# A change to a kernel

A Trainium2 kernel in raw Bass. Each change is traced through the code before it is run; then its result is given, and at the end why.

## The inputs

From the reference program:

~~~python
D_MODEL = 1024
BATCH = 1
SEQ = 128
DEPTH = 1
DEC_BATCH = 1
DEC_SEQ = 256
PAST_LEN = 128
GRID_W = 64
N_HEADS_A = 8
HEAD_DIM_A = 64
D_ATT = N_HEADS_A * HEAD_DIM_A
KH_MAX = 8
KW = 16
Q_BLOCK = 128
D_RNN = 512
N_RG_BLOCKS = 8
RG_BLOCK = D_RNN // N_RG_BLOCKS
CONV_W = 4
CONV_PAD = (2, 1)
RG_C = 8.0
N_EXPERTS = 64
TOP_K = 8
N_GROUPS = 8
TOPK_GROUP = 4
D_EXPERT = 256
D_SHARED = 256
ROUTED_SCALE = 2.5
N_MOD = 6
EPS = 1e-6
NEG = -1e30
D_IN = 3 * D_ATT + 2 * D_RNN + 2 * D_MODEL
SPLITS = (D_ATT, 2 * D_ATT, 3 * D_ATT, 3 * D_ATT + D_RNN, 3 * D_ATT + 2 * D_RNN, 3 * D_ATT + 2 * D_RNN + D_MODEL)
kernel_name = "hybrid_natten_rglru_moe_diffusion_step"
~~~

The reference program's inputs, by name, type and shape:

~~~text
x_prompt: float32 [1, 128, 1024]
x_sample: float32 [1, 256, 1024]
cache_k: float32 [1, 1, 128, 8, 64]
cache_v: float32 [1, 1, 128, 8, 64]
state_h_fwd: float32 [1, 1, 512]
state_h_bwd: float32 [1, 1, 512]
c: float32 [1, 1024]
c_ctx: float32 [1024]
norm1_g: float32 [1, 1024]
norm2_g: float32 [1, 1024]
final_g: float32 [1024]
w_ada: float32 [1, 1024, 6144]
b_ada: float32 [1, 6144]
w_in: float32 [1, 1024, 4608]
rpb: float32 [1, 8, 15, 31]
conv_w: float32 [1, 4, 512]
conv_b: float32 [1, 512]
rg_wa: float32 [1, 2, 8, 64, 64]
rg_ba: float32 [1, 2, 512]
rg_wx: float32 [1, 2, 8, 64, 64]
rg_bx: float32 [1, 2, 512]
rg_lam: float32 [1, 2, 512]
w_pa: float32 [1, 512, 1024]
w_pb: float32 [1, 512, 1024]
w_out: float32 [1, 1024, 1024]
w_router: float32 [1, 1024, 64]
b_router: float32 [1, 64]
w_gate_e: float32 [1, 64, 1024, 256]
w_up_e: float32 [1, 64, 1024, 256]
w_down_e: float32 [1, 64, 256, 1024]
w_gate_s: float32 [1, 1024, 256]
w_up_s: float32 [1, 1024, 256]
w_down_s: float32 [1, 256, 1024]
~~~

## The kernel

This version passes the check below. Parts that the changes do not touch are left out, as marked.

~~~python
from contextlib import ExitStack
import concourse.bass as bass
from concourse import mybir
F32 = mybir.dt.float32
BF16 = mybir.dt.bfloat16
I32 = mybir.dt.int32
F32R = mybir.dt.float32r
ALU = mybir.AluOpType
ACT = mybir.ActivationFunctionType
AX = mybir.AxisListType.X
P = 128
D = 1024
KD = D // P
# ... lines 14 to 18 left out
GW = 64
KH, KW = 8, 16
DRNN = 512
CT = DRNN // P
NE, TOPK, NG = 64, 8, 8
GE = NE // NG
# ... lines 25 to 29 left out
CAP = P
HALF = P // 2
# ... lines 32 to 44 left out
NSIDE, NLATE = 2 * FIRST_BLK, 2 * LATER_BLK
# ... lines 46 to 57 left out
LOWEST = -3.0e38
CH = 256
# ... lines 60 to 66 stand in the diff
                norm1_g, norm2_g, final_g, w_ada, b_ada, w_in, rpb, conv_w, conv_b,
                rg_wa, rg_ba, rg_wx, rg_bx, rg_lam, w_pa, w_pb, w_out,
# ... lines 69 to 71 left out
    with ctx:
        KB = 1024
        arena = ctx.enter_context(nc.sbuf_tensor("arena", [P, 207 * 256 + 200], F32))
        base = 16512
        def at(name, shape, kb, dt=F32):
            return nc.alloc_sbuf_tensor_at(name, shape, dt, offset=int(base + kb * KB))
        def sem(name):
            return ctx.enter_context(nc.semaphore(name))
        bank = [ctx.enter_context(nc.psum_tensor(f"bank{i}", [P, 512], F32)) for i in range(8)]
        x_sb = at("x_sb", [P, TT, D], 0)
        gate_ffn = at("gate_ffn", [P, 2, D], 24)
# ... lines 83 to 85 left out
        def little(name, shape, dt=F32, size=4):
            n = 1
            for s in shape[1:]:
                n *= s
            t = at(name, shape, place[0], dt)
            place[0] += ((n * size + 31) // 32 * 32) / KB
            assert place[0] <= limit[0], name
            return t
# ... lines 94 to 101 stand in the diff
        g2_sb = little("g2_sb", [P, KD])
        mod_t = little("mod_t", [P, 6, KD, 2])
# ... lines 104 to 131 left out
        EX = 44
        SLOTS, HIGHS = 4, 2
        chunk_raw = ([at(f"chunk_raw{i}", [P, 2048], EX + 8 * i) for i in range(SLOTS)]
# ... lines 135 to 159 left out
        gate_mix = at("gate_mix", [P, 2, D], 12)
# ... lines 161 to 167 left out
        oa_t = at("oa_t", [P, 4, NTOK], EX + 147.5)
        oa_lo = at("oa_lo", [P, 4, NTOK], EX + 147.5, F32R)
# ... lines 170 to 177 stand in the diff
        col_mask = at("col_mask", [P, GW], 22.5)
        xg = [at(f"xg{i}", [P, D], 12 + 4 * i) for i in range(2)]
# ... lines 180 to 239 left out
        fill = little("fill", [P, NSIDE])
        seq_expert = at("seq_expert", [1, NSEQ], EX + 162.5, I32)
        ffn = [at(f"ffn{t}", [P, D], EX + 4 * t) for t in range(TT)]
        squared = [at(f"squared{t}", [P, D], EX + 24 + 4 * t) for t in range(TT)]
        place_r = at("place_r", [P, NTOK], EX + 112, F32R)
        tok_no = at("tok_no", [P, NTOK], EX + 113.5)
        y_hi = at("y_hi", [P, D], EX + 116, F32R)
        y_lo = at("y_lo", [P, D], EX + 120, F32R)
# ... lines 248 to 253 stand in the diff
        chunks = [("ada", i) for i in range(8)] + [("in", j) for j in in_order[:4]] + pair(0) + [("in", j) for j in in_order[4:6]]
        for j in range(1, 8):
# ... lines 256 to 258 left out
        slot, ring_next = [], 2
        for kind, i in chunks:
# ... lines 261 to 266 left out
        number = {c: n for n, c in enumerate(chunks)}
        project_of = [(j, m) for j in in_order for m in range({4: 1, 5: TT}.get(j, 2))]
        VALUE_BANK = (2, 3, 1)
        through = {j: n + 1 for n, (j, m) in enumerate(project_of)}
        NPROJ, FIRST_G = len(project_of), through[5]
        used = [{"ada": ("ada_mm", i + 1), "in": ("w_mm", through.get(i, 0) if kind == "in" else 0),
                 "pa": ("merge_mm", 8 * i + 4), "pb": ("merge_mm", 8 * i + 8), "out": ("out_mm", 3 * (i + 1))}[kind] for kind, i in chunks]
        splits = [n for n, (kind, i) in enumerate(chunks) if kind != "ada" and (kind, i) != ("in", in_order[0])]
        split_no = {n: j for j, n in enumerate(splits)}
        arrival, so_far = [], [0] * (SLOTS + 2)
        for n, (kind, i) in enumerate(chunks):
            so_far[slot[n]] += 16
# ... lines 279 to 297 stand in the diff
        gu_ready = [sem(f"gu_ready{i}") for i in range(RING)]
        dn_ready = [sem(f"dn_ready{i}") for i in range(RING)]
# ... lines 300 to 302 left out
            def go(ins):
                count[0] += 1
                ins.then_inc(s, 1)
                eng.wait_ge(s, count[0])
# ... lines 307 to 330 left out
        def sides_at(u, first):
            cut = WIDE if kind_of(u, first) == "M" else HALF
# ... lines 333 to 335 left out
        def col_of(u, first):
# ... lines 337 to 345 stand in the diff
        assert EPG % RING == 0
# ... lines 347 to 385 left out
        def _(sp):
            def load_weights(n):
                kind, i = chunks[n]
                dst, loaded = chunk_raw[slot[n]], chunk_loaded[slot[n]]
                if before_in_slot[n] is not None:
# ... lines 391 to 405 stand in the diff
                                 w_in[0].rearrange("(p k) n -> p k n", k=KD)[:, 4 * (i - 4):4 * (i - 4) + 4, at_c:at_c + DATT]).then_inc(loaded, 16)
                elif kind == "in":
                    sp.dma_start(by_k, w_in[0].rearrange("(p k) n -> p k n", k=KD)[:, :, cols]).then_inc(loaded, 16)
                elif kind in ("pa", "pb"):
                    w = w_pa if kind == "pa" else w_pb
                    sp.dma_start(dst[:, :].rearrange("p (k n) -> p k n", k=4),
                                 w[0].rearrange("(k p) n -> p k n", p=P)[:, :, 512 * i:512 * i + 512]).then_inc(loaded, 16)
                else:
                    at_k, at_c = 4 * (i % 2), 512 * (i // 2)
                    sp.dma_start(dst[:, :].rearrange("p (k n) -> p k n", k=4),
                                 w_out[0].rearrange("(k p) n -> p k n", p=P)[:, at_k:at_k + 4, at_c:at_c + 512]).then_inc(loaded, 16)
# ... lines 417 to 485 left out
        def _(pool):
            go = link(pool, S["pool_step"])
            go(pool.memset(ident[:, :], 0.0))
            pool.affine_select(out=ident[:, :], in_=ident[:, :], compare_op=ALU.not_equal, fill=1.0, base=0,
                               pattern=[[-1, P]], channel_multiplier=1).then_inc(S["ident_made"], 1)
# ... lines 491 to 502 left out
            for r in range(2):
                rows = slice(GW * r, GW * r + GW)
                low = col_mask[rows, 0:GW - KW]
                go(pool.affine_select(out=low, in_=low, compare_op=ALU.is_ge, fill=-BIG, base=KW // 2,
                                      pattern=[[1, GW - KW]], channel_multiplier=-1))
                high = col_mask[rows, KW:GW]
                ins = pool.affine_select(out=high, in_=high, compare_op=ALU.is_ge, fill=-BIG, base=KW // 2 - 1 - KW,
                                         pattern=[[-1, GW - KW]], channel_multiplier=1)
                ins.then_inc(S["mask_made"], 1)
            pool.wait_ge(S["mask_made"], 2)
            pool.memset(xr_pad[:, :, 0:2], 0.0).then_inc(S["zero_filled"], 1)
            pool.memset(xr_pad[:, :, NCTX + 2:LAT0 + 2], 0.0).then_inc(S["zero_filled"], 1)
            pool.memset(xr_pad[:, :, RC + 2:RC + 3], 0.0).then_inc(S["zero_filled"], 1)
            pool.wait_ge(S["consts"], 3)
            for t in range(TT):
# ... lines 518 to 530 stand in the diff
                pool.dma_start(vec_rows[at_row:at_row + n, :], ap.rearrange("a (t p) -> (a t) p", p=P)).then_inc(S["vec_loaded"], 16)
                at_row += n
            pool.wait_ge(S["rpb_loaded"], 7 * 16)
            go(pool.tensor_copy(rpb_rep[:, :, :], rpb_pad[:, :].unsqueeze(1).to_broadcast([7 * H, 8, P])))
            pool.wait_ge(S["zero_filled"], 3)
# ... lines 536 to 549 left out
            for kind, sides in enumerate((1, 2)):
                for back in range(2):
                    by_place = rank_of[:, 2 * kind + back, :].rearrange("p (h a e j) -> p h a e j", h=2, a=2, j=4)
                    step, behind = (-sides if back else sides), (2 if kind and back else 1)
                    for h in range(2):
# ... lines 555 to 558 left out
                            go(count(at_h[:, 0, 0:7, j], [[step, 7]], start + 7 * sides * j))
# ... lines 560 to 573 stand in the diff
            for back in range(2):
# ... lines 575 to 581 left out
            go(pool.affine_select(out=order_f[:, :], in_=order_f[:, :], compare_op=ALU.is_gt, fill=0.0, base=0,
                                  pattern=[[1, P]], channel_multiplier=-1))
            go(pool.affine_select(out=order_f[:, :], in_=order_f[:, :], compare_op=ALU.not_equal, fill=MARK, base=0,
                                  pattern=[[-1, P]], channel_multiplier=1))
            pool.tensor_copy(order_b[:, :], order_f[:, :]).then_inc(S["tables_made"], 1)
# ... lines 587 to 594 left out
            pool.tensor_tensor(key_col_bias[:, :], key_col_bias[:, :], fixed_col[:, :], ALU.add).then_inc(S["tables_made"], 1)
# ... lines 596 to 618 left out
            caps(shift[:, :], float).then_inc(S["tables_made"], 1)
# ... lines 620 to 662 left out
        def _(act):
# ... lines 664 to 667 left out
            act.dma_start(b_t[:, :, :], b_ada[0].rearrange("(i p k) -> p i k", i=6, k=KD)).then_inc(S["cond_loaded"], 16)
            def squares(n, junk, signal):
                for t in range(TT):
                    if n == 0:
                        act.wait_ge(rows_loaded[t], 16)
                    else:
                        act.wait_ge(S["out_done"], TT + t + 1)
                    act.activation(junk[:, t, :], x_sb[:, t, :], ACT.Square,
                                   accum_out=sumsq[:, n, t:t + 1]).then_inc(signal, 1)
            squares(0, xhat, S["squares_summed"])
# ... lines 678 to 686 stand in the diff
                for k in range(4 * half, 4 * half + 4):
                    ins = act.activation(h_t[:, k, 0:P], bank[k // 4][:, (k % 4) * P:(k % 4 + 1) * P], ACT.Identity,
                                         scale=scale1[:, k, 0:1], bias=mod_t[:, 0, k, 0:1])
                ins.then_inc(S["h_ctx"], 1)
            for half in range(2):
# ... lines 692 to 694 left out
                act.activation(h_hi[:, ks, :], h_t[:, ks, :], ACT.Copy).then_inc(S["h_high"], 1)
# ... lines 696 to 702 left out
            def evacuate(n):
# ... lines 704 to 707 left out
                    act.sem_inc(S["w_evac"], 1)
# ... lines 709 to 725 left out
                else:
                    ins = act.activation(gb[:, 2 * (j - 14) + m, :], src[:, 0:NTOK], ACT.Tanh, scale=0.5)
                ins.then_inc(S["w_evac"], 1)
            def split_after(i):
                split_high(act, number[("in", in_order[i + 2])])
            def grow(n, dst, by):
# ... lines 732 to 742 stand in the diff
            for n in range(4, 6):
                evacuate(n)
            split_after(2)
            act.wait_ge(S["decay_ready"], 1)
            for n in range(16):
                kind, d, t = n // 8, n // CT % 2, n % CT
                act.wait_ge(S["gates_mm"], n + 1)
# ... lines 750 to 779 left out
            act.wait_ge(S["ckt_mm"], 1)
            act.activation(ck_t[:, :, :].rearrange("p m s -> p (m s)"), bank[0][:, :], ACT.Copy).then_inc(S["ckt_evac"], 1)
            act.wait_ge(S["kn_mm"], 1)
            act.activation(k_new[:, :], bank[1][:, :], ACT.Copy).then_inc(S["kn_evac"], 1)
            evacuate(16)
            split_after(8)
# ... lines 786 to 792 stand in the diff
            act.dma_start(new_k[0, 0].rearrange("s h d -> s (h d)"), k_new[:, :]).then_inc(S["kv_stored"], 16)
            act.dma_start(new_v[0, 0].rearrange("s h d -> s (h d)"), v_sb[:, 0, :]).then_inc(S["kv_stored"], 16)
# ... lines 795 to 844 left out
            act.activation(h_last_rows[:, :], bank[6][0:8, 0:P], ACT.Copy).then_inc(S["hl_copied"], 1)
# ... lines 846 to 848 left out
            act.wait_ge(S["merge_done"], KD)
            act.dma_start(final_g_sb[:, :], final_g.rearrange("(a n) -> a n", a=1).to_broadcast([P, D])).then_inc(S["late_loaded"], 16)
            act.dma_start(router_b[:, :], b_router[0:1, :].to_broadcast([P, NE])).then_inc(S["late_loaded"], 16)
            act.dma_start(w_router_sb[:, :, :], w_router[0].rearrange("(p k) n -> p k n", k=KD)).then_inc(S["router_loaded"], 16)
# ... lines 853 to 859 stand in the diff
                               accum_out=sumsq[:, 1, t:t + 1]).then_inc(S["squares_summed"], 1)
            act.wait_ge(S["scale2_ready"], 1)
            for t in range(TT):
# ... lines 863 to 867 left out
                ins.then_inc(S["h2_act"], 1)
# ... lines 869 to 901 left out
            def rows_out(i, col, done, outs=(5, 6)):
                act.wait_ge(S["dn_half"], i + 1)
                act.wait_ge(S["idx_ready"], i + 1)
                for half in range(2):
                    if half:
                        act.wait_ge(S["dn_used"], done)
                    act.activation(y_hi[:, half * 512:half * 512 + 512], bank[outs[half]][:, :], ACT.Copy,
                                   scale=slot_gate[:, col:col + 1]).then_inc(S["y_ready" if half else "y_half"], 1)
            def block_turn(b, first, last=False):
                for u in range(BPG0 if first else BPG):
# ... lines 912 to 921 left out
                    if first and u == 1:
# ... lines 923 to 930 stand in the diff
                shared_out(n)
# ... lines 932 to 936 left out
            for t in range(TT):
                act.wait_ge(S["x2_ready"], t + 1)
# ... lines 939 to 945 left out
        def _(pe):
# ... lines 947 to 954 left out
            pe.wait_ge(S["ident_made"], 1)
            for t in range(TT):
                pe.wait_ge(S["xhat1"], t + 1)
                for k in range(KD):
                    dst = bank[k // 4][:, (k % 4) * P:(k % 4 + 1) * P] if t == 0 else \
# ... lines 960 to 1009 stand in the diff
                j, m = project_of[n]
                if n >= 2 and ks[0] == 0:
                    pe.wait_ge(S["w_evac"], n - 1)
                out = bank[2 + n % 2]
                if j == in_order[0]:
                    c = number[("in", j)]
                    if n == 0:
                        pe.wait_ge(chunk_loaded[slot[c]], arrival[c])
# ... lines 1018 to 1035 left out
                else:
# ... lines 1037 to 1039 left out
                    for k in ks:
                        mm = three_products(out[:, 0:NTOK], [a[:, k * CH + m * P:k * CH + (m + 1) * P] for a in w],
# ... lines 1042 to 1050 stand in the diff
                kind, d, t = n // 8, n // CT % 2, n % CT
                if n >= 4:
                    pe.wait_ge(S["gates_tanh"], n - 3)
                pe.matmul(bank[(0, 1, 4, 5)[n % 4]][:, 0:RC], block_w[:, d, kind, t, :], xc[:, t, :],
# ... lines 1055 to 1075 stand in the diff
                mm = pe.transpose(bank[0][:, m * P:(m + 1) * P], ck_raw[:, m * P:(m + 1) * P], ident[:, :])
            mm.then_inc(S["ckt_mm"], 1)
            pe.wait_ge(S["w_evac"], 16)
            for m in range(4):
# ... lines 1080 to 1096 stand in the diff
                    pe.wait_ge(S["exp_done"], 2 * s)
                of = lambda e: q_t[half_rows(e), q, t * P:(t + 1) * P]
# ... lines 1099 to 1308 left out
            def gate_up(u, b, first):
# ... lines 1310 to 1312 left out
                for k in range(KD):
                    for x in experts:
                        wide = gu[slot_of(x, first)][:, :].rearrange("p (g k n) -> p g k n", g=2, n=FE)
                        for at_x in tiles_of(x, u, first):
                            cols = slice(k * CAP + at_x.start, k * CAP + at_x.stop)
# ... lines 1318 to 1321 left out
            def down(u, b, first, outs=(bank[5], bank[6])):
# ... lines 1323 to 1329 left out
                for half in range(2):
                    for k in range(2):
                        for x in experts:
                            wc = slice(k * D + 512 * half, k * D + 512 * half + 512)
                            for at_x in tiles_of(x, u, first):
                                cols = slice(k * CAP + at_x.start, k * CAP + at_x.stop)
# ... lines 1336 to 1364 left out
            def place_ending(b):
# ... lines 1366 to 1393 left out
                for t, half, out in outs[0:3]:
                    product(out, t, y_lo, half, stop=True, matrix=place_end[1]).then_inc(S["place_mm"], 1)
                pe.wait_ge(S["y_low"], 2 * i + 4)
                for t, half, out in outs[3:6]:
                    product(out, t, y_lo, half, stop=True, matrix=place_end[1]).then_inc(S["place_mm"], 1)
            def block_turn(b, first, last=False):
                for u in range(BPG0 if first else BPG):
                    i = block_no(b, u, first)
                    after_place = not first or u >= 2
                    pe.wait_ge(S["x_first"], i + 1)
# ... lines 1404 to 1416 stand in the diff
                        down(u - 1, b, first)
                    elif not first:
                        down(BPG - 1, b - 1, False)
                    pe.wait_ge(S["act_ready"], i + 1)
                    for k in range(2):
                        mm = pe.transpose(bank[4][:, k * P:(k + 1) * P], act_sb[:, k:FE:2], ident[:, :])
                    mm.then_inc(S["at_mm"], 1)
# ... lines 1424 to 1437 stand in the diff
                    place_ending(b)
# ... lines 1439 to 1455 left out
        def _(dve):
            go = link(dve, S["dve_step"])
            CW, CB, BA, BX, LAM, H0 = 0, 16, 20, 28, 36, 44
            def normalise(n, t, dst, signal):
                dve.tensor_scalar(dst[:, t, :], x_sb[:, t, :], rstd[:, n, t:t + 1], None, ALU.mult).then_inc(signal, 1)
# ... lines 1461 to 1485 stand in the diff
            dve.wait_ge(S["xt1"], TT)
            for k in range(KD):
                ins = dve.tensor_scalar(h_t[:, k, P:NTOK], bank[2 + k // 2][:, (k % 2) * 2 * P:(k % 2 + 1) * 2 * P],
                                        scale1[:, k, 1:2], mod_t[:, 0, k, 1:2], ALU.mult, ALU.add)
# ... lines 1490 to 1496 left out
            dve.tensor_copy(vec_t[:, :], bank[7][:, 0:NVEC]).then_inc(S["vec_copied"], 1)
# ... lines 1498 to 1514 left out
            go(dve.scalar_tensor_tensor(softplus[:, :], neg_lam[:, :], 0.0, softplus[:, :], ALU.max, ALU.add))
            go(dve.tensor_scalar(decay2[:, :], softplus[:, :], -RG_C, None, ALU.mult))
            dve.tensor_scalar(decay[:, :], softplus[:, :], -RG_C / 2, None, ALU.mult).then_inc(S["decay_ready"], 1)
            for t in range(CT):
# ... lines 1519 to 1537 stand in the diff
                go(dve.tensor_tensor(gate_e[:, d, :, :], gate_e[:, d, :, :], gate_i[:, d, :, :], ALU.mult))
            def scan(d):
                dve.wait_ge(S["a_done"], 8)
                for t in range(CT):
                    for lo, hi, init in ((0, NCTX, 0.0), (LAT0, RC, vec_t[:, H0 + CT * d + t:H0 + CT * d + t + 1])):
# ... lines 1543 to 1554 stand in the diff
            dve.wait_ge(S["gelu_done"], 1)
            for lo, hi, at_tok in ((0, NCTX, 0), (LAT0, RC, NCTX)):
                dst = ob_t[:, :, at_tok:at_tok + hi - lo]
# ... lines 1558 to 1566 stand in the diff
                if s:
# ... lines 1568 to 1599 left out
                    dve.tensor_tensor(ob_lo[:, :, :], ob_t[:, :, :], ob_hi[:, :, :].bitcast(F32), ALU.subtract).then_inc(S["ob_split"], 1)
# ... lines 1601 to 1603 left out
                    dve.tensor_tensor(oa_lo[:, q, :], oa_t[:, q, :], oa_hi[:, q, :].bitcast(F32), ALU.subtract).then_inc(S["oa_ready"], 1)
# ... lines 1605 to 1618 left out
                    dve.scalar_tensor_tensor(g, g, 1.0, bank[m][:, 0:NTOK], ALU.add, ALU.mult).then_inc(S["merge_gated"], 1)
# ... lines 1620 to 1623 left out
                    dve.scalar_tensor_tensor(g, g, 1.0, bank[4 + m][:, 0:NTOK], ALU.add, ALU.mult).then_inc(S["merge_gated"], 1)
                    dve.wait_ge(S["merge_gated"], 8 * i + m + 5)
                    at_m = 4 * i + m
                    dve.tensor_tensor(merged[:, at_m, :], ga[:, at_m, :], gb[:, at_m, :], ALU.add).then_inc(S["merge_done"], 1)
# ... lines 1628 to 1633 left out
            def scale_rows(t):
                cond = int(t > 0)
                dve.wait_ge(S["xt2"], 2 * t + 1)
                for k in range(4):
                    ins = dve.tensor_scalar(h2_t[:, k, t * P:(t + 1) * P], bank[4 + 2 * t % 4][:, k * P:(k + 1) * P],
                                            scale2[:, k, cond:cond + 1], mod_t[:, 3, k, cond:cond + 1], ALU.mult, ALU.add)
                ins.then_inc(S["h2_ready"], 1)
# ... lines 1641 to 1647 stand in the diff
                cols = slice(512 * half, 512 * half + 512)
                dve.wait_ge(S["out_mm"], TT * (2 * half + 1) + t + 1)
                go(dve.tensor_tensor(gated[:, n % 2, :], bank[t if half == 0 else (3, 0, 1)[t]][:, :], gate_mix[:, int(t > 0), cols], ALU.mult))
                dve.tensor_tensor(x_sb[:, t, cols], x_sb[:, t, cols], gated[:, n % 2, :], ALU.add).then_inc(S["out_done"], 1)
                if n == TT - 1:
                    split_low(dve, number[("out", 3)])
                    dve.wait_ge(S["mod_copied"], 4)
# ... lines 1655 to 1681 left out
            spread = lambda ap: ap.rearrange("p t g -> p (t g)").unsqueeze(2).to_broadcast([P, TT * NG, GE])
# ... lines 1683 to 1711 left out
            def select(i, u, first=False):
                kind, at_u = kind_of(u, first), onehot[u % 2]
# ... lines 1714 to 1784 left out
                dve.tensor_copy(x_t[:, 512:1024], bank[1][:, :]).then_inc(S["x_second"], 1)
# ... lines 1786 to 1831 left out
            def block_turn(b, first, last=False):
                for u in range(BPG0 if first else BPG):
# ... lines 1834 to 1842 left out
                    dve.tensor_tensor(act_sb[:, :], silu_sb[:, :], bank[2 + u % 2][:, FE:2 * FE],
                                      ALU.mult).then_inc(S["act_ready"], 1)
                    if not ending:
                        x_copy(i + 1)
# ... lines 1847 to 1853 stand in the diff
                    dve.wait_ge(S["at_mm"], i + 1)
                    dve.tensor_copy(a_t[:, :], bank[4][:, 0:FE]).then_inc(S["a_ready"], 1)
# ... lines 1856 to 1865 left out
                if last:
                    for half in range(2):
                        place_low(i, col_of(BPG - 1, False), half, (3, 7))
# ... lines 1869 to 1875 stand in the diff
            def matrix_into(dst, col):
                dve.tensor_scalar(dst[:, :], tok_no[:, :], slot_val[:, col:col + 1], float(EMPTY),
                                  ALU.subtract, ALU.is_equal).then_inc(S["place_made"], 1)
# ... lines 1879 to 1882 left out
            def place_low(i, col, half, outs=(5, 6)):
                cols = slice(512 * half, 512 * half + 512)
                dve.wait_ge(S["y_ready" if half else "y_half"], i + 1)
                dve.scalar_tensor_tensor(y_lo[:, cols], bank[outs[half]][:, :], slot_gate[:, col:col + 1],
                                         y_hi[:, cols].bitcast(F32), ALU.mult, ALU.subtract).then_inc(S["y_low"], 1)
            def place_sums(i, u, lo, hi):
                for n, (t, half, out) in list(enumerate(place_outs(u)))[lo:hi]:
                    cols = slice(512 * half, 512 * half + 512)
                    dve.wait_ge(S["place_mm"], 6 * i + (n + 1))
                    dve.tensor_tensor(ffn_acc[t][:, cols], ffn_acc[t][:, cols], out[:, :], ALU.add).then_inc(S["place_out"], 1)
# ... lines 1893 to 1900 left out
                    dve.tensor_tensor(x_sb[:, t, :], x_sb[:, t, :], ffn[t][:, :], ALU.add).then_inc(S["x2_ready"], 1)
# ... lines 1902 to 1932 left out
~~~

## The check

Each version is built for the chip and then run in the instruction-level simulator with its race detector on. The run must end, and the outputs must be finite and agree with the reference within bounds. A version can fail by a data race, a semaphore race, a deadlock, NaN or inf, wrong values, a read of memory that it has not written, or a refusal by the build. The simulator fills memory that was never written with NaN and refuses most reads of bytes that still belong to an earlier tile.

## Change 1, to the kernel above

~~~diff
--- before.py
+++ after.py
@@ -60,7 +60,8 @@
 QW = 32
 NQ = P // QW
 MODS = (0, 1, 3, 4, 2, 5)
-NADA = 4 * len(MODS)
+NMOD = len(MODS) // 2
+NADA = KD * NMOD
 NPAIR = H // 2
 NSTEP = 3 * NPAIR
 def hybrid_step(nc, x_prompt, x_sample, cache_k, cache_v, state_f, state_b, c, c_ctx,
@@ -94,8 +95,6 @@
         ident = little("ident", [P, P])
         cond_raw = little("cond_raw", [P, 2, KD])
         cond_t = little("cond_t", [P, KD, QW])
-        pick = little("pick", [P, 2, P])
-        fold = little("fold", [P, 2])
         fold_junk = little("fold_junk", [P, 1])
         b_t = little("b_t", [P, 6, KD])
         g1_sb = little("g1_sb", [P, KD])
@@ -170,8 +169,9 @@
         ob_lo = at("ob_lo", [P, CT, NTOK], EX + 141.4375, F32R)
         oa_hi = at("oa_hi", [P, 4, NTOK], EX + 105.125, F32R)
         ob_hi = at("ob_hi", [P, CT, NTOK], EX + 111.25, F32R)
-        m_late = at("m_late", [P, D], 28)
-        m_row = [at(f"m_row{i}", [P, D], EX + 155.5 + 4 * i) for i in range(2)]
+        m_row = [at(f"m_row{i}", [P, 512], EX + 155.5 + 2 * i) for i in range(2)]
+        gate_rows = at("gate_rows", [P, 512], EX + 159.5)
+        bias_rows = at("bias_rows", [P, 512], EX + 161.5)
         block_w = at("block_w", [P, 2, 2, CT, P], 12)
         k_new = at("k_new", [P, DATT], 20)
         rpb_pad = at("rpb_pad", [7 * H, P], 22)
@@ -248,6 +248,7 @@
         place_end = [place_r, at("place_end", [P, NTOK], 16, F32R)]
         ffn_acc = [at(f"ffn_acc{t}", [P, D], EX + 48 + 4 * t) for t in range(TT)]
         rpb_dram = nc.dram_tensor("rpb_dram", (7 * H, GW * P), F32, kind="Internal").ap()
+        gate_dram = nc.dram_tensor("gate_dram", (2, 2 * D), F32, kind="Internal").ap()
         h2_dram = nc.dram_tensor("h2_dram", (NTOK, D), F32, kind="Internal").ap()
         in_order = (6, 7, 0, 1, 8, 9, 2, 3, 4, 5) + tuple(range(10, 18))
         pair = lambda j: [("ada", 8 + 2 * j), ("ada", 9 + 2 * j)]
@@ -279,19 +280,19 @@
             arrival.append(so_far[slot[n]])
         S = {n: sem(n) for n in """cond_loaded vec_loaded cache_loaded bias_loaded block_loaded
             late_loaded router_loaded rpb_loaded
-            pool_step ident_made pick_made zero_filled consts mask_made tables_made
+            pool_step ident_made zero_filled consts mask_made tables_made
             squares_summed rstd_made norm_made xhat1 xt1 xhat2 xt2
             cond_silu chunk_high chunk_ready ada_mm ada_row m_spread mod_copied h_ctx h_made h_high h_ready scale1_ready vec_mm vec_copied soft_step
-            decay_ready w_mm w_evac ckt_mm ckt_evac kn_mm kn_evac kv_stored rpb_stored row_biased
+            decay_ready w_mm w_evac ckt_mm ckt_evac kn_mm kn_evac kv_stored rpb_stored row_biased gate_stored gate_loaded
             s_mm max_ready exp_done p_ready pt_mm pt_evac o_mm o_evac
             conv_done gates_mm gates_tanh e2_done e2_capped root_done a_done gelu_done ob_ready
             hl_ready hl_mm hl_copied hl_stored
-            oa_high ob_high oa_ready ob_split merged_high merged_ready h2_act merge_mm merge_gated merge_done bc_mm bc_evac out_mm out_done h2_ready h2r_mm h2r_evac h2_stored
+            oa_high ob_high oa_ready ob_split merged_high merged_ready h2_act merge_mm merge_gated merge_done out_mm out_done h2_ready h2r_mm h2r_evac h2_stored
             scale2_ready router_mm score_done chosen_ready rank_mm passes_ready tables_ready
             gates_made sides_mm sides_evac picks_made sorted_mm gu_used dn_used
             sh_mm sh_silu sh_act sh_at_mm sh_at shd_mm shd_evac shared_loaded shared_dn_loaded early_mm
             dve_step pool_turn sp_turn num_step onehot_ready idx_mm idx_ready xgt_mm x_first x_second silu_done act_ready
-            at_mm a_ready y_ready x2_ready y_done out_stored late_row dn_half y_half y_low place_made place_mm place_out""".split()}
+            at_mm a_ready y_ready x2_ready y_done out_stored dn_half y_half y_low place_made place_mm place_out""".split()}
         chunk_loaded = [sem(f"chunk_loaded{i}") for i in range(SLOTS + 2)]
         gathered = [sem(f"gathered{i}") for i in range(2)]
         rows_loaded = [sem(f"rows_loaded{t}") for t in range(TT)]
@@ -337,9 +338,6 @@
             return (u - AHEAD) % UN if first else u % UN
         SHARED_BANK = (2, 3, 5)
         SHARED_OUT = (6, 3, 5)
-        SPREAD_TURN = 0
-        def spread_bank(n):
-            return bank[(2 + (SPREAD_TURN + 1) % 2, 0, 1, 4)[n]]
         FIRST_LOADS = [turns[True][u][0] for u in range(FIXED)]
         SLOT0 = [(0, 3, 1, 4, 2)[x % RING] for x in range(EPG0)]
         SLOT = [(0, 3, 1, 4, 2)[(EPG0 + x) % RING] for x in range(EPG)]
@@ -391,15 +389,10 @@
                     sp.wait_ge(S[used[before_in_slot[n]][0]], used[before_in_slot[n]][1])
                 cols = slice(i * CH, (i + 1) * CH)
                 by_k = dst[:, :].rearrange("p (k n) -> p k n", k=KD)
-                if kind == "ada" and i < 8:
-                    a, c = divmod(i, 4)
-                    sp.dma_start(dst[:, :].rearrange("p (k n) -> p k n", k=2),
-                                 w_ada[0].rearrange("(p k) n -> p k n", k=KD)[:, 2 * c:2 * c + 2, D * MODS[a]:D * MODS[a] + D]).then_inc(loaded, 16)
-                elif kind == "ada":
-                    a, h, r = i // 4, i // 2 % 2, i % 2
-                    at_c = D * MODS[a] + 512 * h
-                    sp.dma_start(dst[:, :].rearrange("p (k n) -> p k n", k=NQ),
-                                 w_ada[0].rearrange("(p k) n -> p k n", k=KD)[:, NQ * r:NQ * r + NQ, at_c:at_c + 512]).then_inc(loaded, 16)
+                if kind == "ada":
+                    m, k = MODS[2 * (i // KD):2 * (i // KD) + 2], i % KD
+                    sp.dma_start(dst[:, :].rearrange("p (m n) -> p m n", m=2),
+                                 w_ada[0].rearrange("(p k) (m n) -> p k m n", k=KD, n=D)[:, k, m[0]:m[1] + 1:m[1] - m[0], :]).then_inc(loaded, 16)
                 elif kind == "in" and i in (4, 5):
                     at_c = 2 * DATT
                     sp.dma_start(dst[:, :].rearrange("p (k n) -> p k n", k=4),
@@ -518,13 +511,7 @@
                 pool.wait_ge(S["squares_summed"], t + 1)
                 go(pool.tensor_scalar(rstd[:, 0, t:t + 1], sumsq[:, 0, t:t + 1], 1.0 / D, EPS, ALU.mult, ALU.add))
                 pool.tensor_tensor(rstd[:, 0, t:t + 1], rstd[:, 0, t:t + 1], minus_half[:, 0:1], ALU.pow).then_inc(S["rstd_made"], 1)
-            go(pool.memset(fold[:, :], 0.0))
-            for q in range(NQ):
-                go(pool.affine_select(out=fold[:, :], in_=fold[:, :], compare_op=ALU.not_equal, fill=1.0, base=-QW * q,
-                                      pattern=[[-1, 2]], channel_multiplier=1))
-            go(pool.affine_select(out=fold[:, :], in_=fold[:, :], compare_op=ALU.not_equal, fill=1.0, base=-2,
-                                  pattern=[[0, 2]], channel_multiplier=1))
-            pool.tensor_copy(pick[:, :, :], fold[:, :].unsqueeze(2).to_broadcast([P, 2, P])).then_inc(S["pick_made"], 1)
+            pool.memset(bias_rows[:, :], 0.0).then_inc(S["zero_filled"], 1)
             at_row = 0
             for ap, n in ((conv_w[0], 16), (conv_b, 4), (rg_ba[0], 8), (rg_bx[0], 8), (rg_lam[0], 8),
                           (state_f[0], 4), (state_b[0], 4)):
@@ -560,14 +547,21 @@
                         go(count(at_h[:, :, 7, :], [[32 * sides, 2], [8 * sides, 4]], 7 * (behind + 1) * sides + n))
                         for j in range(4 - behind, 4):
                             go(pool.memset(at_h[:, 1, 7, j:j + 1], float((HALF - 4 + j) * sides + n)))
-            for a in range(4, 6):
-                pool.wait_ge(S["ada_row"], 2 * a + 2)
-                if a == 5:
-                    pool.wait_ge(S["row_biased"], 16)
-                pool.dma_start(m_row[a % 2][2:3, :], b_ada[0:1, D * MODS[a]:D * MODS[a] + D]).then_inc(S["row_biased"], 16)
+            pool.wait_ge(S["zero_filled"], 7)
+            for n, m in enumerate(MODS[4:]):
+                for c in range(2):
+                    pool.dma_start(bias_rows[HALF * n + c:HALF * n + HALF:QW, :],
+                                   b_ada[0:1, D * m:D * m + D].rearrange("a (h n) -> (a h) n", h=2)).then_inc(S["row_biased"], 16)
+            pool.wait_ge(S["ada_row"], NMOD + 1)
+            for c in range(2):
+                pool.dma_start(gate_dram[c:c + 1, :].rearrange("a (q n) -> (a q) n", q=NQ), gate_rows[c:P:QW, :]).then_inc(S["gate_stored"], 16)
+            pool.wait_ge(S["gate_stored"], 32)
+            pool.wait_ge(S["gates_mm"], 16)
+            def spread_rows(dst, n):
+                pool.dma_start(dst[:, :, :], gate_dram[:, D * n:D * n + D].unsqueeze(0).to_broadcast([P, 2, D])).then_inc(S["gate_loaded"], 16)
+            spread_rows(gate_mix, 0)
             pool.wait_ge(S["w_mm"], NPROJ)
-            pool.wait_ge(S["row_biased"], 32)
-            pool.tensor_copy(m_late[:, :], m_row[1][:, :]).then_inc(S["late_row"], 1)
+            spread_rows(gate_ffn, 1)
             pool.wait_ge(S["merge_done"], KD)
             pool.wait_ge(S["merge_mm"], 2 * KD)
             pool.memset(ones_b[:, :], 1.0).then_inc(S["tables_made"], 1)
@@ -678,9 +672,8 @@
             act.wait_ge(S["cond_loaded"], 80)
             act.wait_ge(S["zero_filled"], 1)
             act.activation(cond_t[:, :, 0:2].rearrange("p k c -> p c k"), cond_raw[:, :, :], ACT.Silu).then_inc(S["cond_silu"], 1)
-            for a in range(2):
-                act.wait_ge(S["ada_mm"], 4 * a + 4)
-                act.activation(m_row[a % 2][:, 512:1024], bank[7][:, :], ACT.Copy).then_inc(S["ada_row"], 1)
+            act.wait_ge(S["ada_mm"], KD)
+            act.activation(m_row[0][:, 256:512], bank[6][:, 256:512], ACT.Copy).then_inc(S["ada_row"], 1)
             act.wait_ge(S["scale1_ready"], 1)
             act.wait_ge(S["xt1"], TT)
             for half in range(2):
@@ -732,11 +725,6 @@
                 for t in range(CT * (n % 2), CT * (n % 2) + CT):
                     act.activation(dst[:, t // CT, t % CT, :], gate_r[:, t // CT, t % CT, :], ACT.Exp, scale=by[:, t:t + 1],
                                    bias=by[:, t:t + 1]).then_inc(S["e2_done" if dst is gate_e else "a_done"], 1)
-            def spread_copy(i, dst, scale):
-                for n in range(4):
-                    act.wait_ge(S["bc_mm"], 8 if i and n == 2 else 4 * i + n + 1)
-                    act.activation(dst[:, n // 2, 512 * (n % 2):512 * (n % 2) + 512], (spread_bank(n) if i else bank[4 + n % 2])[:, :],
-                                   ACT.Copy, scale=scale).then_inc(S["bc_evac"], 1)
             for n in range(4):
                 evacuate(n)
             split_after(1)
@@ -786,7 +774,6 @@
             for n in range(17, 20):
                 evacuate(n)
             split_after(9)
-            spread_copy(0, gate_mix, 0.5)
             act.activation(fold_junk[:, :], quarter[:, 0:1], ACT.Exp)
             act.wait_ge(S["kn_evac"], 1)
             act.wait_ge(S["w_evac"], FIRST_G)
@@ -853,7 +840,7 @@
             for n in range(number[("out", 2)], number[("out", 3)] + 1):
                 split_high(act, n)
             act.activation(fold_junk[:, :], quarter[:, 0:1], ACT.Sigmoid)
-            act.wait_ge(S["late_row"], 1)
+            act.wait_ge(S["gate_stored"], 32)
             for t in range(TT):
                 act.wait_ge(S["out_done"], TT + t + 1)
                 act.activation(xhat2[:, t, :], x_sb[:, t, :], ACT.Square, scale=D ** -0.5,
@@ -923,8 +910,6 @@
                         act.wait_ge(S["num_step"], 6)
                     if not (first and u == 0):
                         rows_out(i - 1, col_of(u - 1, first), experts[0] if first else b * EPG + (EXPERTS_AHEAD + experts[0]))
-                    if first and u == SPREAD_TURN:
-                        spread_copy(1, gate_ffn, 1.0)
             x_copy(0)
             shared_silu(2)
             for n in range(2 * TT):
@@ -960,50 +945,31 @@
                         bank[2 + k // 2][:, (k % 2) * 2 * P + (t - 1) * P:(k % 2) * 2 * P + t * P]
                     mm = pe.transpose(dst, xhat[:, t, k:D:KD], ident[:, :])
                 mm.then_inc(S["xt1"], 1)
-            def modulate(a, h):
-                for r in range(2):
-                    n = number[("ada", 4 * a + 2 * h + r)]
-                    pe.wait_ge(chunk_loaded[slot[n]], arrival[n])
-                    if n == 0:
-                        pe.wait_ge(S["cond_silu"], 1)
-                    if r == 0 and a:
-                        if a < 5:
-                            pe.wait_ge(S["mod_copied"], a)
-                        else:
-                            pe.wait_ge(S["ada_row"], 2 * a - 1 + h)
-                        if a == 2:
-                            pe.wait_ge(S["vec_copied"], 1)
-                    for q in range(NQ):
-                        mm = pe.matmul(bank[6 + h][q * QW:(q + 1) * QW, :], cond_t[:, r * NQ + q, :],
-                                       chunk_raw[slot[n]][:, q * 512:q * 512 + 512], start=(r == 0), stop=(r == 1))
-                    mm.then_inc(S["ada_mm"], 1)
-            def turn_rows(a):
-                pe.wait_ge(S["ada_row"], 2 * a + 2)
-                for k in range(KD):
-                    mm = pe.transpose(bank[6 + k // 4][:, (k % 4) * P:(k % 4 + 1) * P], m_row[a % 2][:, k:D:KD], ident[:, :])
+            def modulate(i):
+                n, (m, k) = number[("ada", i)], divmod(i, KD)
+                pe.wait_ge(chunk_loaded[slot[n]], arrival[n])
+                if i == 0:
+                    pe.wait_ge(S["cond_silu"], 1)
+                elif i == KD:
+                    pe.wait_ge(S["mod_copied"], 2)
+                for q in range(NQ):
+                    cols = chunk_raw[slot[n]][:, q // 2 * D:q // 2 * D + D]
+                    if m < 2:
+                        mm = pe.matmul(bank[6][q * QW:(q + 1) * QW, :].rearrange("p (k n) -> p k n", k=4), cond_t[:, k, :],
+                                       cols.rearrange("p (n k) -> p k n", k=KD)[:, 4 * (q % 2):4 * (q % 2) + 4, :],
+                                       start=(k == 0), stop=(k == KD - 1))
+                    else:
+                        mm = pe.matmul(bank[7][q * QW:(q + 1) * QW, :], cond_t[:, k, :],
+                                       cols[:, 512 * (q % 2):512 * (q % 2) + 512], start=(k == 0), stop=(k == KD - 1))
+                mm.then_inc(S["ada_mm"], 1)
+            def turn_rows(m):
+                pe.wait_ge(S["ada_row"], m + 2)
+                for j in range(4):
+                    mm = pe.transpose(bank[6][:, j * P:(j + 1) * P], m_row[m][:, j * P:(j + 1) * P], ident[:, :])
                 mm.then_inc(S["m_spread"], 1)
-            def spread(n, out, row):
-                pe.matmul(out[:, :], pick[:, n // 2, :], row[:, 512 * (n % 2):512 * (n % 2) + 512],
-                          start=True, stop=True).then_inc(S["bc_mm"], 1)
-            def modulate_first(a):
-                for c in range(4):
-                    n = number[("ada", 4 * a + c)]
-                    pe.wait_ge(chunk_loaded[slot[n]], arrival[n])
-                    if n == 0:
-                        pe.wait_ge(S["cond_silu"], 1)
-                    if c == 0 and a:
-                        pe.wait_ge(S["mod_copied"], a)
-                    for h in range(2):
-                        for j in range(2):
-                            q = 2 * ((c + h) % 2) + j
-                            at_w = j * D + 512 * h
-                            mm = pe.matmul(bank[6 + h][q * QW:(q + 1) * QW, :], cond_t[:, 2 * c + j, :],
-                                           chunk_raw[slot[n]][:, at_w:at_w + 512], start=(c < 2), stop=(c >= 2))
-                    mm.then_inc(S["ada_mm"], 1)
-            for a in range(2):
-                modulate_first(a)
-                turn_rows(a)
-            pe.wait_ge(S["mod_copied"], 2)
+            for i in range(KD):
+                modulate(i)
+            turn_rows(0)
             pe.wait_ge(S["vec_loaded"], 7 * 16)
             pe.transpose(bank[7][:, 0:NVEC], vec_rows[:, :], ident[0:NVEC, 0:NVEC]).then_inc(S["vec_mm"], 1)
             def project(n, ks=range(KD)):
@@ -1042,9 +1008,12 @@
                                             [a[:, k, :] for a in (h_hi, h_lo)], k == 0, k == KD - 1)
                 if k == KD - 1:
                     mm.then_inc(S["w_mm"], 1)
+            def later(j):
+                for i in (KD + 2 * j, KD + 2 * j + 1):
+                    modulate(i)
             for n in range(6):
                 project(n)
-            modulate(2, 0)
+            later(0)
             pe.wait_ge(S["block_loaded"], 8 * 16)
             pe.wait_ge(S["conv_done"], 1)
             for n in range(16):
@@ -1055,21 +1024,20 @@
                           start=True, stop=True).then_inc(S["gates_mm"], 1)
             project(6)
             project(7)
-            modulate(2, 1)
+            later(1)
             project(8)
-            turn_rows(2)
             project(9)
-            modulate(3, 0)
+            later(2)
             project(10)
             project(11)
-            modulate(3, 1)
+            later(3)
             project(12)
-            turn_rows(3)
+            turn_rows(1)
             project(13)
-            modulate(4, 0)
+            later(4)
             project(14)
             project(15)
-            modulate(4, 1)
+            later(5)
             pe.wait_ge(S["gates_tanh"], 16)
             pe.wait_ge(S["cache_loaded"], 32)
             for m in range(4):
@@ -1080,17 +1048,11 @@
                 mm = pe.transpose(bank[1][:, m * P:(m + 1) * P], k_t[:, m, 0:NCTX], ident[:, :])
             mm.then_inc(S["kn_mm"], 1)
             project(16)
-            modulate(5, 0)
+            later(6)
             for n in range(17, 20):
                 project(n)
-            modulate(5, 1)
-            pe.wait_ge(S["pick_made"], 1)
-            pe.wait_ge(S["row_biased"], 16)
-            for n in range(4):
-                if n >= 2:
-                    pe.wait_ge(S["bc_evac"], n - 1)
-                spread(n, bank[4 + n % 2], m_row[0])
-            pe.wait_ge(S["ada_row"], NADA // 2)
+            later(7)
+            pe.wait_ge(S["ada_row"], NMOD + 1)
             def scores(s):
                 q, t = unit(s)
                 if s:
@@ -1404,13 +1366,9 @@
                     pe.wait_ge(S["x_second"], i + 1)
                     if after_place:
                         pe.wait_ge(S["place_out"], 6 * i - 11)
-                    if first and u == SPREAD_TURN + 1:
-                        pe.wait_ge(S["bc_evac"], 5)
                     gate_up(u, b, first)
                     if after_place:
                         pe.wait_ge(S["place_out"], 6 * i - 6)
-                    if first and u == SPREAD_TURN + 1:
-                        pe.wait_ge(S["bc_evac"], 8)
                     if not last or u + 1 < BPG:
                         turn_tokens(i + 1, u + 1, first)
                     if u:
@@ -1424,14 +1382,8 @@
                     if not last or u + 3 < BPG:
                         pe.wait_ge(S["idx_ready"], i + 3)
                         block_rows(i + 3, u + 3)
-                    if first and u == SPREAD_TURN:
+                    if first and u == 0:
                         pe.wait_ge(S["shd_evac"], 2 * TT)
-                        pe.wait_ge(S["late_row"], 1)
-                        pe.wait_ge(S["x_first"], i + 2)
-                        pe.wait_ge(S["x_second"], i + 2)
-                        pe.wait_ge(S["a_ready"], i + 1)
-                        for n in range(4):
-                            spread(n, spread_bank(n), m_late)
                     if not (first and u == 0) and not (last and u == BPG - 1):
                         place(i - 1, u)
                 if last:
@@ -1461,25 +1413,29 @@
             for t in range(TT):
                 dve.wait_ge(S["rstd_made"], t + 1)
                 normalise(0, t, xhat, S["xhat1"])
-            def row(a, h):
-                dve.wait_ge(S["ada_mm"], 4 * a + 2 * h + 2)
-                dve.tensor_copy(m_row[a % 2][:, 512 * h:512 * h + 512], bank[6 + h][:, :]).then_inc(S["ada_row"], 1)
-            def mod_sum(a):
-                at_mod = mod_t[:, MODS[a], :, :]
-                dve.wait_ge(S["m_spread"], a + 1)
-                for half in range(2):
-                    go(dve.tensor_reduce(at_mod[:, 4 * half:4 * half + 4, :],
-                                         bank[6 + half][:, :].rearrange("p (k q c) -> p k c q", k=4, q=NQ)[:, :, 0:2, :], AX, ALU.add))
-                dve.tensor_tensor(at_mod, at_mod, b_t[:, MODS[a], :].unsqueeze(2).to_broadcast([P, KD, 2]),
-                                  ALU.add).then_inc(S["mod_copied"], 1)
+            def modulations(m):
+                dve.wait_ge(S["m_spread"], m + 1)
+                by_half = bank[6][:, :].rearrange("p (j a h c) -> p a h j c", j=4, a=2, h=2)
+                for a in range(2):
+                    i = MODS[2 * m + a]
+                    dve.tensor_tensor(mod_t[:, i, :, :].rearrange("p (h j) c -> p h j c", h=2), by_half[:, a, :, :, 0:2],
+                                      b_t[:, i, :].rearrange("p (h j) -> p h j", h=2).unsqueeze(3).to_broadcast([P, 2, 4, 2]),
+                                      ALU.add).then_inc(S["mod_copied"], 1)
+            def later_row():
+                dve.wait_ge(S["ada_mm"], 2 * KD)
+                dve.tensor_copy(m_row[1][:, :], bank[6][:, :]).then_inc(S["ada_row"], 1)
+            def gates_in_rows():
+                dve.wait_ge(S["ada_mm"], NADA)
+                dve.wait_ge(S["row_biased"], 64)
+                go(dve.tensor_tensor(gate_rows[:, :], bank[7][:, :], bias_rows[:, :], ALU.add))
+                dve.tensor_scalar(gate_rows[0:HALF, :], gate_rows[0:HALF, :], 0.5, None, ALU.mult).then_inc(S["ada_row"], 1)
             def scales(dst, i, g):
                 go(dve.scalar_tensor_tensor(dst[:, :, :], mod_t[:, i, :, :], 1.0,
                                             g[:, :].unsqueeze(2).to_broadcast([P, KD, 2]), ALU.add, ALU.mult))
             dve.wait_ge(S["cond_loaded"], 80)
-            for a in range(2):
-                dve.wait_ge(S["ada_mm"], 4 * a + 4)
-                row(a, 0)
-                mod_sum(a)
+            dve.wait_ge(S["ada_mm"], KD)
+            dve.tensor_copy(m_row[0][:, 0:256], bank[6][:, 0:256]).then_inc(S["ada_row"], 1)
+            modulations(0)
             dve.wait_ge(S["mod_copied"], 2)
             scales(scale1, 1, g1_sb)
             dve.engine_nop().then_inc(S["scale1_ready"], 1)
@@ -1519,19 +1475,15 @@
                 convolve(t)
             dve.engine_nop().then_inc(S["conv_done"], 1)
             low(3)
-            row(2, 0)
             low(4)
             dve.wait_ge(S["gates_tanh"], 16)
             for d in range(2):
                 go(dve.scalar_tensor_tensor(gate_i[:, d, :, :], gate_i[:, d, :, :], 1.0, xc[:, :, :], ALU.add, ALU.mult))
-            row(2, 1)
             low(5)
-            mod_sum(2)
             dve.wait_ge(S["e2_done"], 8)
             dve.tensor_scalar(gate_e[:, :, :, :], gate_e[:, :, :, :], 1.0, None, ALU.min).then_inc(S["e2_capped"], 1)
-            row(3, 0)
             low(6)
-            row(3, 1)
+            later_row()
             low(7)
             dve.wait_ge(S["root_done"], 1)
             for d in range(2):
@@ -1543,12 +1495,10 @@
                         cut = slice(lo, hi) if d == 0 else slice(hi - 1, lo - 1 if lo else None, -1)
                         go(dve.tensor_tensor_scan(gate_i[:, d, t, cut], gate_r[:, d, t, cut], gate_e[:, d, t, cut],
                                                   init, ALU.mult, ALU.add))
-            mod_sum(3)
+            modulations(1)
             scan(0)
-            row(4, 0)
             low(8)
             scan(1)
-            row(4, 1)
             low(9)
             go(dve.tensor_copy(h_last[:, 0:CT], gate_i[:, 0, :, NCTX - 1]))
             dve.tensor_copy(h_last[:, CT:2 * CT], gate_i[:, 1, :, 0]).then_inc(S["hl_ready"], 1)
@@ -1558,9 +1508,8 @@
                 go(dve.tensor_tensor(dst, gate_i[:, 0, :, lo:hi], gate_i[:, 1, :, lo:hi], ALU.add))
                 go(dve.tensor_tensor(dst, dst, yg[:, :, at_tok:at_tok + hi - lo], ALU.mult))
             dve.engine_nop().then_inc(S["ob_ready"], 1)
-            row(5, 0)
             low(10)
-            row(5, 1)
+            gates_in_rows()
             low(11)
             split_next = 12
             for s in range(NSTEP + 1):
@@ -1641,7 +1590,7 @@
             def normalise2(t):
                 dve.wait_ge(S["rstd_made"], TT + t + 1)
                 normalise(1, t, xhat2, S["xhat2"])
-            dve.wait_ge(S["bc_evac"], 4)
+            dve.wait_ge(S["gate_loaded"], 16)
             split_low(dve, number[("out", 2)])
             for n in range(2 * TT):
                 half, t = divmod(n, TT)
@@ -1847,7 +1796,7 @@
                     placing = not (first and u == 0)
                     if placing:
                         if first and u == 1:
-                            dve.wait_ge(S["zero_filled"], 7)
+                            dve.wait_ge(S["zero_filled"], 8)
                         if not ending:
                             place_matrix(u - 1, first)
                         place_low(i - 1, col_of(u - 1, first), 0)
@@ -1869,7 +1818,7 @@
                     ending_sums(i)
             def sums_in(i):
                 dve.wait_ge(S["place_out"], 6 * i - 6)
-                dve.wait_ge(S["bc_evac"], 8)
+                dve.wait_ge(S["gate_loaded"], 32)
                 for t in range(TT):
                     go(dve.tensor_tensor(ffn_acc[t][:, :], ffn_acc[t][:, :], gate_ffn[:, int(t > 0), :], ALU.mult))
                     go(dve.tensor_tensor(x_sb[:, t, :], x_sb[:, t, :], ffn_acc[t][:, :], ALU.add))
~~~

### Trace

1. Hunks in order.
 - Constants: NMOD = 3, NADA = 24.
 - `pick` and `fold` go.
 - `m_row` shrinks to two [P,512] tiles. `gate_rows`, `bias_rows` and the DRAM tensor `gate_dram` are new. `m_late` goes.
 - Semaphores: `pick_made`, `bc_mm`, `bc_evac` and `late_row` go; `gate_stored` and `gate_loaded` are added.
 - sp: one layout for all "ada" chunks.
 - pool: a memset of `bias_rows`, four bias DMAs, two stores to `gate_dram`, two broadcast loads into `gate_mix` and `gate_ffn`.
 - act: one copy from bank 6; `spread_copy` goes; a wait becomes `gate_stored` 32.
 - pe: `modulate(i)`, `turn_rows(m)`, `later(j)`; the spreads and their waits go.
 - dve: `modulations`, `later_row`, `gates_in_rows`; waits on `gate_loaded` 16 and 32; `zero_filled` 7 becomes 8.

2. Chunk layout. For i = 0, m = (0,1), k = 0, slice 0:2:1. For i = 15, m = (3,4), k = 7. For i = 23, m = (2,5), slice 2:6:3 gives 2 and 5. Each fills 2 × 1024 = 2048 columns of the slot. `pair(j)` for j = 0..7 names chunks 8..23, so 24 in all. `used` expects `ada_mm` i + 1, and each `modulate` increments once. The eight `later(j)` calls stand where the eight half-modulates stood, so the ring order is kept.

3. Arithmetic of the first two groups. Quadrant q takes modulation q // 2 and half q % 2; the moving view is `p (n k) -> p k n`, so output column j·128 + n holds d = 8n + 4(q%2) + j. After the four transposes, bank 6 holds at partition n the columns j·128 + 64a + 32h + c. `by_half` splits as (j a h c), and the target is k = 4h + j. These agree. The sources have three free dims, which the Trainium skill's 3-D tensor_tensor pattern holds. `start=(k == 0)` acts per bank and quadrant, by the skill's PSUM page, so the four quadrants do not disturb one another.

4. Counts on `ada_row`: act 1 and dve 1 give 2, which `turn_rows(0)` awaits; `later_row` gives 3, which `turn_rows(1)` awaits; `gates_in_rows` gives 4 = NMOD + 1. `mod_copied` rises by 2 per `modulations`, so the waits of 2 and 4 hold. `later_row` needs `ada_mm` 16, as `row(3, 1)` did at the same place; `gates_in_rows` needs 24, as `row(5, 1)` did.

5. Is bank 7 overwritten while vectors are still read? The wait on `vec_copied` is gone, and `modulate(16)` in `later(4)` is the first new writer. PE earlier waits on `conv_done`, which dve raises after the copy with `vec_copied`; convolution follows that copy in dve's order. Bank 6 is guarded by `mod_copied` 2 at i = 8, and by `ada_row` 3 before the second turn. Closed.

6. Gate rows. Rows c and c + 32 hold modulation 2, rows c + 64 and c + 96 modulation 5. `bias_rows[HALF*n + c : HALF*n + HALF : QW]` names those same rows. The 0.5 falls on rows 0..63, the mix gate, as the old scale did. `gate_rows[c:P:QW]` writes four rows of 512 into row c of `gate_dram`, so columns 0..1023 are the mix gate. Both stores are awaited at 32 before the loads. `row_biased` is awaited at its total, 4 × 16 = 64.

7. `zero_filled`. Pool's wait for 7 must cover the memset of `bias_rows`, and dve's final count becomes 8. Three `xr_pad` fills are printed; other fills lie in left-out lines, so whether six come before the new one cannot be counted. The old 7 plus one is consistent with 8.

8. Space. `bias_rows` ends at EX + 163.5 = 207.5 KB, the end of the old second `m_row`. `gate_rows` is read until `gate_stored` 32, which act awaits before the `xhat2` squares. `block_w` occupies 12..20, as `gate_mix` does; the wait on `gates_mm` 16 covers its readers. `gate_ffn` is 24..32, and its load waits for `w_mm` NPROJ. What lies at 24..28 before that is left out; the old `m_late` used only 28..32 at that moment.

9. `gate_loaded`. Pool issues `spread_rows(gate_mix, 0)` with +16, then waits only for `w_mm` NPROJ, then issues `spread_rows(gate_ffn, 1)` with +16 on the same semaphore. dve waits `gate_loaded` 16 before reading `gate_mix`, and 32 much later. Can the second load's increments satisfy the wait for 16? The Trainium skill's DMA page says a DMA counts with up to sixteen independent +1 writes, and that with two DMAs in flight on one semaphore a wait for 16 can pass before the first has landed.

10. Does anything force the first load to finish before the second is issued? `w_mm` comes from PE's projections, which depend on chunk loads and evacuations; no printed line of PE, act or pool awaits `gate_loaded`. dve's own wait for 16 stands after the merges, past the projections, so it does not hold the second load back. Say 10 engines of the first load and 6 of the second have posted: the value is 16 and dve reads a `gate_mix` lacking some partitions.

11. Could the shared pool queue order them? The skill states that two DMAs through one queue are not ordered in completion. The old code, by contrast, put `pool.wait_ge(S["row_biased"], 16)` between its two loads on one semaphore while PE waited for 16. No such wait stands between the two loads here. The wait on 32 counts both in full and is sound.

12. The modulation arithmetic and the counts of `ada_mm`, `ada_row` and `mod_copied` hold. The `zero_filled` count and the earlier contents of 24..28 rest on unseen lines. The fault met on the printed lines is the wait for `gate_loaded` 16, which increments of two unordered DMAs can meet. With a race detector on, that is expected as a semaphore race, ahead of any damage to values.

Verdict before the run: it fails with a semaphore race (chance of passing: 13 in 100).

### Result

The version failed with a data race.

~~~text
PsumBankConflict: PSUM bank conflict (core 0): Activation READ(bank6) and the earlier DVE READ(bank6) both use PSUM bank 6, partitions 0-31, and nothing orders them: the earlier instruction is DVE instruction #4 and engine Activation is only synchronized with DVE instructions through #3.
Prior Instruction I-7032 : DVE TensorCopy wait:S[ada_mm]>=8 out=[dt.float32@m_row0_135_set:[[512, 128], [1, 256]]] in=[dt.float32@bank6_set:[[512, 128], [1, 256]]]  update:S[ada_row]++1
Current Instruction I-1687 : ACT Activation wait:S[ada_mm]>=8 out=[dt.float32@m_row0_135_set+256:[[512, 128], [1, 256]]] in=[dt.float32@bank6_set+256:[[512, 128], [1, 256]], 0, 1, 0] func=ActivationFunctionType.Copy  update:S[ada_row]++1
~~~

## Trying a fix

The message sets ACT's read of `bank6` columns 256 to 511 (I-1687) against DVE's read of columns 0 to 255 (I-7032). Both wait only for `ada_mm` >= 8, the count `modulate(7)` reaches, so nothing separates them; different columns do not help, as two engines' reads still share a bank and quadrant. The change set this off by gathering the row in bank 6 alone, where the old halves lay in banks 6 and 7. The repair can order the readers. DVE's copy raises `ada_row` to 1, so ACT can wait for that; ACT's own increment, the second, comes after its wait, and PE's wait for 2 stays right. No other printed ACT and DVE pair in the changed lines shares bank 6 or 7 with nothing to order it. The `gate_loaded` fault of steps 9 to 11 is mended too: Pool waits for 16 before the second load.

~~~diff
--- before.py
+++ after.py
@@ -562,4 +562,5 @@
             spread_rows(gate_mix, 0)
             pool.wait_ge(S["w_mm"], NPROJ)
+            pool.wait_ge(S["gate_loaded"], 16)
             spread_rows(gate_ffn, 1)
             pool.wait_ge(S["merge_done"], KD)
@@ -674,4 +675,5 @@
             act.activation(cond_t[:, :, 0:2].rearrange("p k c -> p c k"), cond_raw[:, :, :], ACT.Silu).then_inc(S["cond_silu"], 1)
             act.wait_ge(S["ada_mm"], KD)
+            act.wait_ge(S["ada_row"], 1)
             act.activation(m_row[0][:, 256:512], bank[6][:, 256:512], ACT.Copy).then_inc(S["ada_row"], 1)
             act.wait_ge(S["scale1_ready"], 1)
~~~

DVE's copy depends on nothing that ACT does after the new wait, so the new wait closes no cycle, and `ada_row` keeps its totals. Pool's new wait puts the second load's increments after the sixteen that DVE first counts. No space changes. The remaining risk is what the first fault hid: the `zero_filled` counts of 7 and 8, and the earlier users of `bias_rows` and of the space at 24 to 28 rest on left-out lines. A pass is somewhat more likely than not. Chance of passing: 66 in 100.

The patched version passed the check.

The pass confirms that ordering the two copies of `bank6` clears the reported conflict, and that the `zero_filled` counts guessed at from left-out lines end without deadlock. The patch cures the fault; it was not run on a chip. It gives up the overlap of the two copies, which may not run together because both read the same quadrants of one bank; DVE could also copy the whole row, with the `ada_row` waits lowered. The `gate_loaded` hunk, never tested alone, is not proven by a run; it holds back Pool's second load, which a semaphore of its own would avoid.

## Why change 1 failed

The Trainium skill's PSUM page gives the rule: two engines on one bank and quadrant collide, reads against reads included, at disjoint columns too. Before the change, Activation read `bank[7]` and DVE's `row(a, 0)` read `bank[6]`, so the same shared wait did no harm.

A chip would be harmed too whenever the reads overlap: the page measured `PSUM_COLLISION` and wrong data for a ScalarE read with a VectorE read. The failing version on a chip: not run.

The trace in hindsight. Step 4 stopped short at "act 1 and dve 1 give 2, which `turn_rows(0)` awaits". The count is true, but the step never asked whether the two copies may run together. Step 5 did ask about bank 6, but only about later writers. It was assumed without checking that two reads of disjoint columns need no order.

Steps 9 to 11 found a second fault, one semaphore `gate_loaded` for two loads that no printed line orders. The first run stopped before that point, and no run had this fault without the bank conflict, so none has shown it. The argument stands by the code: the second load's increments were ordered neither after DVE's wait for 16 nor after the first load's increments. The patched version orders them after the latter.

Step 12 was wrong to give it as the fault met on the printed lines, since the bank 6 reads are printed too and come far earlier. The verdict's semaphore race was therefore wrong as well: the run ended with a data race. The other printed counts hold on recounting: 24 chunks, `ada_row` ending at 4, and 207.5 KB.

To carry over. When a change moves a matmul result to another PSUM bank or gathers into one bank what lay in two, check bank and quadrant for every pair of unordered accesses by two different engines, reads against reads included; disjoint columns do not separate them.
